# A change to a kernel

A Trainium2 kernel in Tile. Each change is traced through the code before it is run; then its result is given, and at the end why.

## The inputs

From the reference program:

~~~python
D_MODEL = 1024
BATCH = 1
SEQ = 512
DEPTH = 1
GRID_W = 64
CTX_LEN = 256
HEAD_DIM = 64
N_HEADS = 16
N_KV_HEADS = 4
GROUP = N_HEADS // N_KV_HEADS
ATTN_W = N_HEADS * HEAD_DIM
KV_W = N_KV_HEADS * HEAD_DIM
WINDOW = 128
ATTN_BLOCK = 128
ATTN_SCALE = HEAD_DIM ** -0.5
ROPE_BASE = 10000.0
ROPE_PAIRS = HEAD_DIM // 4
POOL_WINDOWS = (2, 4, 8, 16)
N_POOL_GROUPS = len(POOL_WINDOWS)
POOL_W = D_MODEL
POOL_GROUP_W = POOL_W // N_POOL_GROUPS
IN_W = ATTN_W + 2 * KV_W + POOL_W + 2 * D_MODEL
SPLIT_POINTS = (ATTN_W, ATTN_W + KV_W, ATTN_W + 2 * KV_W,
                ATTN_W + 2 * KV_W + POOL_W, ATTN_W + 2 * KV_W + POOL_W + D_MODEL)
N_EXPERTS = 32
TOP_K = 4
D_FF = D_MODEL
SWIGLU_ALPHA = 1.702
SWIGLU_LIMIT = 7.0
EXPERT_BLOCK = 128
NORM_EPS = 1e-5
NEG_INF = -1e30
kernel_name = 'hybrid_dit_gqa_pool_moe_block'
_drawn_inputs = setup_inputs
def setup_inputs(seed: int = 0) -> dict:
    key = jax.random.key(seed)
    ks = jax.random.split(key, 24)
    def nrm(k, shape, scale):
        return jax.random.normal(k, shape, jnp.float32) * scale
    D = D_MODEL
    return {
        'x': nrm(ks[0], (BATCH, SEQ, D), 1.0),
        'c': nrm(ks[1], (BATCH, D), 1.0),
        'ctx': nrm(ks[2], (BATCH, CTX_LEN, D), 1.0),
        'c_ctx': nrm(ks[3], (D,), 1.0),
        'w_ada': nrm(ks[4], (DEPTH, D, 6 * D), 0.5 * D ** -0.5),
        'b_ada': nrm(ks[5], (DEPTH, 6 * D), 0.02),
        'norm1_g': 1.0 + nrm(ks[6], (DEPTH, D), 0.02),
        'norm2_g': 1.0 + nrm(ks[7], (DEPTH, D), 0.02),
        'w_in': nrm(ks[8], (DEPTH, D, IN_W), D ** -0.5),
        'b_in': nrm(ks[9], (DEPTH, IN_W), 0.02),
        'attn_sink': nrm(ks[10], (DEPTH, N_HEADS), 0.5),
        'w_pool': nrm(ks[11], (DEPTH, N_POOL_GROUPS, POOL_GROUP_W, POOL_GROUP_W), POOL_GROUP_W ** -0.5),
        'pool_scale': 1.0 + nrm(ks[12], (DEPTH, POOL_W), 0.02),
        'w_attn_br': nrm(ks[13], (DEPTH, ATTN_W, D), ATTN_W ** -0.5),
        'w_pool_br': nrm(ks[14], (DEPTH, POOL_W, D), POOL_W ** -0.5),
        'w_out': nrm(ks[15], (DEPTH, D, D), D ** -0.5),
        'w_router': nrm(ks[16], (DEPTH, D, N_EXPERTS), D ** -0.5),
        'b_router': nrm(ks[17], (DEPTH, N_EXPERTS), 0.01),
        'w_gu': nrm(ks[18], (DEPTH, N_EXPERTS, D, 2 * D_FF), D ** -0.5),
        'b_gu': nrm(ks[19], (DEPTH, N_EXPERTS, 2 * D_FF), 0.02),
        'w_down': nrm(ks[20], (DEPTH, N_EXPERTS, D_FF, D), D_FF ** -0.5),
        'b_down': nrm(ks[21], (DEPTH, N_EXPERTS, D), 0.02),
        'final_g': 1.0 + nrm(ks[22], (D,), 0.02),
    }
def setup_inputs(seed=0):
    import zlib
    import numpy as np
    out = dict(_drawn_inputs(seed))
    spreads = {}
    factors = {'ctx': 3.335,
     'norm1_g': 8.0,
     'norm2_g': 19.682,
     'b_in': 6.552,
     'attn_sink': 8.0,
     'pool_scale': 7.963,
     'b_router': 48.84,
     'b_gu': 42.091,
     'b_down': 64.0,
     'final_g': 8.326}
    for name, (base, spread) in spreads.items():
        noise = np.random.default_rng([zlib.crc32(name.encode()), seed]).standard_normal(out[name].shape)
        drawn = base * np.exp(spread * noise) if base else spread * noise
        out[name] = __import__('jax').numpy.asarray(drawn.astype(out[name].dtype))
    for name, factor in factors.items():
        out[name] = (out[name] * factor).astype(out[name].dtype)
    return out
~~~

## The kernel

This version passes the check below. Parts that the changes do not touch are left out, as marked.

~~~python
from contextlib import ExitStack
import numpy as np
import concourse.bass as bass
import concourse.tile as tile
from concourse import mybir
from concourse._compat import with_exitstack
F32 = mybir.dt.float32
F32R = mybir.dt.float32r
BF = mybir.dt.bfloat16
I32 = mybir.dt.int32
U32 = mybir.dt.uint32
AF = mybir.ActivationFunctionType
ALU = mybir.AluOpType
AX = mybir.AxisListType
P = 128
D = 1024
L = 512
LC = 256
KT = D // P
NT = L // P
NTC = LC // P
HD = 64
NKV = 4
GRP = 4
SCALE = HD ** -0.5
EPS = 1e-5
NE = 32
TOPK = 4
LIMIT = 7.0
ALPHA = 1.702
BIG = 4096.0
NEG = -1e30
POOL_W = (2, 4, 8, 16)
PAD = 8
OQ, OK, OV, OU, OGA, OGP = 0, 1024, 1280, 1536, 2560, 3584
R_C, R_CC, R_N1, R_PS, R_BIN, R_BADA, R_END = 0, 8, 16, 24, 32, 68, 84
def shape_constants():
    pos = np.arange(L)
# ... lines 39 to 51 left out
        lo = np.clip(pos - w // 2, 0, L)
        hi = np.clip(pos + w // 2, 0, L)
# ... lines 54 to 56 left out
def body(ctx, tc, x, c, cx, c_ctx, w_ada, b_ada, norm1_g, norm2_g, w_in, b_in, attn_sink, w_pool,
# ... lines 58 to 60 left out
    dbg = dbg or {}
# ... lines 62 to 66 left out
    w_gu, b_gu, w_down, b_down = w_gu[0], b_gu[0], w_down[0], b_down[0]
    out = out[0]
    cp = ctx.enter_context(tc.tile_pool(name="cp", bufs=1))
    sp = ctx.enter_context(tc.tile_pool(name="sp", bufs=1))
    wk = ctx.enter_context(tc.tile_pool(name="wk", bufs=1))
    ps = ctx.enter_context(tc.tile_pool(name="ps", bufs=1, space=bass.MemoryType.PSUM))
    dp = ctx.enter_context(tc.tile_pool(name="dp", bufs=1, space=bass.MemoryType.DRAM))
    def slot(i, shape, dt, name):
        return sp.tile(shape, dt, tag=f"s{i}", name=name)
    wac = {"i": 0}
    def wa(shape, dt, name, i=None):
        if i is None:
            i = wac["i"] % 2
            wac["i"] += 1
        return wk.tile(shape, dt, tag=f"wa{i}", bufs=1, name=name)
    def wb(shape, dt, name):
        return wk.tile(shape, dt, tag="wb", bufs=5, name=name)
    def small(shape, dt, name, bufs=4):
        return wk.tile(shape, dt, tag=f"sm_{name}", bufs=bufs, name=name)
    def ps_s(name):
        return ps.tile([P, 1024], F32, tag="S", bufs=2, name=name)
    def ps_b(tag, name):
        return ps.tile([P, 512], F32, tag=tag, bufs=2 if tag == "PT" else 1, name=name)
    rr = {"i": 0}
    def ps_any(name):
        rr["i"] += 1
        tag = ("PT", "PV", "PT", "PJ")[rr["i"] % 4]
        return ps_b(tag, name)
    def split(hi, lo, raw, eng="act"):
        if eng == "act":
            act.copy(hi, raw)
        elif eng == "pool":
            pool.tensor_copy(hi, raw)
        else:
            dve.tensor_copy(hi, raw)
        dve.tensor_sub(lo, raw, hi.bitcast(F32))
    def mm3(o, lh, ll, rh, rl, n, last=True, first=True):
        k = 0
        for i in range(n):
            for a, b in ((lh, rh), (ll, rh), (lh, rl)):
                pe.matmul(o, a(i), b(i), start=first and k == 0, stop=last and k == 3 * n - 1)
                k += 1
    jp = cp.tile([P, P], I32, name="jp")
    pool.iota(jp, pattern=[[1, P]], base=0, channel_multiplier=-1)
    ident = cp.tile([P, P], F32, name="ident")
    dve.tensor_scalar(ident, jp, 0.0, None, op0=ALU.is_equal)
# ... lines 113 to 119 left out
        src = x if i < 2 else cx
# ... lines 121 to 124 left out
    col = cp.tile([P, R_END], F32, name="col")
    act.copy(col, pv[:, :R_END])
    sil = cp.tile([P, KT, 2], F32, name="sil")
    sg = cp.tile([P, 2 * KT], F32, name="sg")
# ... lines 129 to 131 left out
    ss = cp.tile([P, 6], F32, name="ss")
    rs = cp.tile([P, 6], F32, name="rs")
    half = cp.tile([P, 6], F32, name="half")
    pool.memset(half, -0.5)
    def rsqrt(o, s, n, nm):
        v = small([P, 6], F32, "rv", 2)
        t = small([P, 6], F32, "rt", 2)
        dve.tensor_scalar(v[:, :n], s, 1.0 / D, EPS, op0=ALU.mult, op1=ALU.add)
        pool.tensor_tensor(o, v[:, :n], half[:, :n], op=ALU.pow)
        dve.tensor_mul(t[:, :n], o, o)
        dve.tensor_mul(t[:, :n], t[:, :n], v[:, :n])
        dve.tensor_scalar(t[:, :n], t[:, :n], -0.5, 1.5, op0=ALU.mult, op1=ALU.add)
        dve.tensor_mul(o, o, t[:, :n])
# ... lines 145 to 154 left out
    def hxa(v):
        return lambda k: hx[v][k // 4][:, k % 4, :]
    mod = cp.tile([P, 16, 2], F32, name="mod")
    sca = cp.tile([P, KT, 2], F32, name="sca")
# ... lines 159 to 198 left out
    RD = (9, 10)
    def load_w(src, name):
        raw = slot(RD[ring["r"] % len(RD)], [P, KT, 256], F32, name)
        ring["r"] += 1
        nc.sync.dma_start(raw, src.rearrange("(k p) n -> p k n", p=P))
        return raw
    def hw(shape, dt, name):
        return wk.tile(shape, dt, tag="hw", bufs=4, name=name)
    def halves(raw, m, eng="act"):
        hi = hw([P, KT, P], F32R, "whi")
        lo = hw([P, KT, P], F32R, "wlo")
        split(hi, lo, raw[:, :, m * P:(m + 1) * P], eng)
        return (lambda k: hi[:, k, :]), (lambda k: lo[:, k, :])
    identb = cp.tile([P, P], BF, name="identb")
    pool.tensor_copy(identb, ident)
    mprev = cp.tile([P, P], BF, name="mprev")
    dve.tensor_scalar(mprev, jp, 0.0, NEG, op0=ALU.is_lt, op1=ALU.mult)
    mnext = cp.tile([P, P], BF, name="mnext")
    dve.tensor_scalar(mnext, jp, 0.0, NEG, op0=ALU.is_gt, op1=ALU.mult)
    onesf = cp.tile([P, P], F32, name="onesf")
    pool.memset(onesf, 1.0)
    ones1 = onesf[0:1, :]
    sink = cp.tile([P, 16], F32, name="sink")
    nc.sync.dma_start(sink, bass.AP(tensor=attn_sink.tensor, offset=attn_sink.offset, ap=[[0, P], [1, 16]]))
    nsink = cp.tile([P, 16], F32, name="nsink")
# ... lines 224 to 227 left out
    bv = cp.tile([1, 256], F32, name="bv")
    nc.sync.dma_start(bv, b_in[0:1, OV:OV + 256])
    swap = [(i + 16) % 32 for i in range(32)]
    def bcol(off, m):
        return col[:, R_BIN + off // P + m:R_BIN + off // P + m + 1]
    def roped(pt, off, m, nm):
        t = wb([P, L], F32, "rope_t")
        act.activation(t, pt, AF.Identity, bias=bcol(off, m), scale=1.0)
        t2 = wb([P, L], F32, "rope_s")
        dve.stream_shuffle(t2, t, swap)
        pool.tensor_mul(t, t, rope[:, 0:L])
        dve.tensor_mul(t2, t2, rope[:, L:])
        dve.tensor_add(t, t, t2)
        return t
# ... lines 242 to 244 left out
    raw = load_w(w_in[:, OK:OK + 256], "wk_")
    for m in range(2):
        wh, wl = halves(raw, m)
        pt = ps_s("kps")
# ... lines 249 to 264 left out
    raw = load_w(w_in[:, OV:OV + 256], "wv_")
    wh, wl = slot(6, [P, KT, 256], F32R, "wvh"), slot(7, [P, KT, 256], F32R, "wvl")
# ... lines 267 to 276 left out
        pt = ps_any("vps")
# ... lines 278 to 283 left out
        raw = load_w(w_in[:, OQ + g * 256:OQ + g * 256 + 256], "wq_")
# ... lines 285 to 297 left out
    def att_a(g, n, qs):
        lo_b, hi_b = max(n - 1, 0), min(n + 1, NT - 1)
        nl = hi_b - lo_b + 1
        W = LC + nl * P
# ... lines 302 to 305 left out
        for h in range(GRP):
            hd = GRP * g + h
            S = ps_s("S")
# ... lines 309 to 336 left out
    def att_b(g, n, prob, at):
# ... lines 338 to 340 left out
        for j in range(nk):
# ... lines 342 to 344 left out
            ph = wk.tile([P, L], F32R, tag="ph", bufs=3, name="ph")
            pl = wk.tile([P, L], F32R, tag="pl", bufs=3, name="pl")
# ... lines 347 to 351 left out
        tv = wk.tile([64, L], F32, tag="tv", bufs=1, name="tv")
        act.copy(tv, o[64:128, :])
        ot = wk.tile([P, 2, P], F32, tag="ot", bufs=1, name="ot")
# ... lines 355 to 360 left out
    def zip_run(a, b):
        res = None
        live = [t for t in (a, b) if t is not None]
        while live:
            for t in list(live):
                try:
                    r = next(t)
                    if r is not None:
                        res = r
                except StopIteration:
                    live.remove(t)
        return res
    gz = dp.tile([2 * KT, P, L], F32, name="gz")
    gst = {"raw": None}
    def gate_tile(i):
        off, m = (OGA, OGP)[i // KT], i % KT
        if m % 2 == 0:
            gst["raw"] = load_w(w_in[:, off + m * P:off + (m + 2) * P], "wg_")
        wh, wl = halves(gst["raw"], m % 2)
        pt = ps_b("PJ", "gps")
        mm3(pt, wh, wl, hxa(0), hxa(1), KT)
        z = wb([P, L], F32, "gzt")
        act.activation(z, pt, AF.Identity, bias=bcol(off, m), scale=1.0)
        nc.sync.dma_start(gz[i], z)
    at = []
# ... lines 386 to 398 left out
        nxt = zip_run(att_a(g, n, qcur) if u < 4 * NKV else None,
                      att_b(prev[0], prev[1], prob, at[prev[0]]) if prev else None)
# ... lines 401 to 411 left out
    if "at" in dbg:
        for g in range(NKV):
            nc.sync.dma_start(dbg["at"][g], at[g].bitcast(F32))
        return
    def bc_row(ap1d, n):
        return bass.AP(tensor=ap1d.tensor, offset=ap1d.offset, ap=[[0, P], [1, n]])
    inv = [slot(("17a", "17b")[i], [P, 2, L], F32, "inv") for i in range(2)]
# ... lines 419 to 422 left out
    for g, w in list(enumerate(POOL_W))[::-1]:
        raw = load_w(w_in[:, OU + g * 256:OU + (g + 1) * 256], "wu_")
        wpr = wk.tile([P, 2, 256], F32, tag="pl", bufs=3, name="wpr")
        nc.sync.dma_start(wpr, w_pool[g].rearrange("(k p) n -> p k n", p=P))
        wph = wk.tile([P, 2, 256], F32R, tag="ph", bufs=3, name="wph")
        wpl = wk.tile([P, 2, 256], F32R, tag="pl", bufs=3, name="wpl")
# ... lines 429 to 463 left out
    def hsel(tiles, v):
        return lambda k: tiles[k // 2][:, v, k % 2, :]
    rowb = [wa([P, 2, D], F32, f"rowb{i}") for i in range(2)]
    g1b, s2b, t2b, g2b = rowb[0][:, 0], rowb[0][:, 1], rowb[1][:, 0], rowb[1][:, 1]
    def ada_row(dst, part, cc):
        c0 = part * D + cc * 256
        raw = load_w(w_ada[:, c0:c0 + 256], "wada2")
        o = dst[:, cc * 256:(cc + 1) * 256]
        nc.sync.dma_start(o, bc_row(b_ada[0, c0:c0 + 256], 256))
        ac = wb([P, 256], F32, "adaacc")
        dve.tensor_scalar(ac, raw[:, 0, :], sil[:, 0, 0:1], None, op0=ALU.mult)
        for k in range(1, KT):
            dve.scalar_tensor_tensor(ac, raw[:, k, :], sil[:, k, 0:1], ac, op0=ALU.mult, op1=ALU.add)
        pt = ps_any("adaps")
        pe.matmul(pt[:, 0:256], onesf, ac, start=True, stop=True)
        dve.tensor_add(o, o, pt[:, 0:256])
    rows = [(g1b, 2), (s2b, 4), (t2b, 3), (g2b, 5)]
    mg0 = [slot(("17a", "17b")[v], [P, 2, L], F32R, f"mg0{v}") for v in range(2)]
    mg = [slot(18 + i, [P, 2, 2, L], F32R, f"mg{i}") for i in range(2)]
    mgx = [[wk.tile([P, L], F32R, tag=("ph", "pl")[v], bufs=3, name="mgx") for m in range(2)]
           for v in range(2)]
    def mga(k, v):
        if k < 2:
            return mg0[v][:, k, :]
        return mg[k // 2 - 1][:, v, k % 2, :] if k < 6 else mgx[v][k - 6]
    ga_t = [slot(i, [P, 4, L], F32, f"gatedA{i}") for i in range(2)]
    def branch(i0, wbr, src, cc, fin):
        raw = load_w(wbr[:, cc * 256:(cc + 1) * 256], "wbr_")
        for m in range(2):
            mm = 2 * cc + m
            sg_ = wb([P, L], F32, "sg")
            nc.sync.dma_start(sg_, gz[i0 + mm])
            act.activation(sg_, sg_, AF.Sigmoid)
            wh, wl = halves(raw, m)
            pt = ps_any("brps")
            mm3(pt, wh, wl, hsel(src, 0), hsel(src, 1), KT)
            fin(mm, pt, sg_)
    def fin_a(mm, pt, sg_):
        dve.tensor_mul(ga_t[mm // 4][:, mm % 4, :], pt, sg_)
    def fin_p(mm, pt, sg_):
        dve.tensor_mul(sg_, pt, sg_)
        pool.tensor_add(sg_, sg_, ga_t[mm // 4][:, mm % 4, :])
        split(mga(mm, 0), mga(mm, 1), sg_)
# ... lines 507 to 523 left out
    h2d = dp.tile([L, D], F32, name="h2d")
    x1d = dp.tile([L, D], F32, name="x1d")
    g2d = dp.tile([1, D], F32, name="g2d")
    acc = dp.tile([L + P, D], F32, name="acc")
# ... lines 528 to 530 left out
        raw = load_w(w_out[:, i * 256:(i + 1) * 256], "wo")
        hi = slot((2, 4, 6, 0)[i], [P, KT, 256], F32R, f"woh{i}")
        lo = slot((3, 5, 7, 1)[i], [P, KT, 256], F32R, f"wol{i}")
# ... lines 534 to 541 left out
    br = cp.tile([1, NE], F32, name="br")
    nc.sync.dma_start(br, b_router)
    bdn = hw([NE, D], F32, "bdn")
    nc.sync.dma_start(bdn, b_down)
    dve.tensor_scalar(s2b, s2b, 1.0, None, op0=ALU.add)
    nc.sync.dma_start(n2row, bc_row(norm2_g[0], D))
    dve.tensor_mul(s2b, s2b, n2row)
    iota32 = cp.tile([P, NE], F32, name="iota32")
    pool.iota(iota32, pattern=[[1, NE]], base=0, channel_multiplier=0, allow_small_or_imprecise_dtypes=True)
    iota128 = cp.tile([P, P], F32, name="iota128")
    pool.iota(iota128, pattern=[[1, P]], base=1, channel_multiplier=0, allow_small_or_imprecise_dtypes=True)
    slotc = cp.tile([P, 1], F32, name="slotc")
    pool.iota(slotc, pattern=[[0, 1]], base=L, channel_multiplier=1, allow_small_or_imprecise_dtypes=True)
    tokc = cp.tile([P, NT], F32, name="tokc")
    pool.iota(tokc, pattern=[[P, NT]], base=-int(BIG), channel_multiplier=1,
              allow_small_or_imprecise_dtypes=True)
    lstr = cp.tile([P, P], BF, name="lstr")
    dve.tensor_scalar(lstr, jp, 0.0, None, op0=ALU.is_gt)
    onesb = cp.tile([P, P], BF, name="onesb")
    pool.memset(onesb, 1.0)
    ct = cp.tile([P, NT, NE, 4], F32R, name="ct")
# ... lines 563 to 565 left out
    Mb = cp.tile([P, NT, NE], BF, name="Mb")
    G = cp.tile([P, NT, NE], F32, name="G")
    rank1 = cp.tile([P, NT, NE], F32, name="rank1")
    ss2 = cp.tile([P, NT], F32, name="ss2")
    rs2 = cp.tile([P, NT], F32, name="rs2")
# ... lines 571 to 574 left out
    for t in range(NT):
        ts = slice(t * P, (t + 1) * P)
        xh = slot(13 + t % 2, [P, 2, D], F32, "xh")
        x1, h2 = xh[:, 0], xh[:, 1]
        nc.sync.dma_start(x1, x[ts])
        for i in range(4):
# ... lines 581 to 584 left out
            dve.tensor_mul(h2[:, cs], pt[:, 0:256], g1b[:, cs])
            dve.tensor_add(x1[:, cs], x1[:, cs], h2[:, cs])
        nc.scalar.dma_start(x1d[ts], x1)
        act.activation(h2, x1, AF.Square, accum_out=ss2[:, t:t + 1])
        rsqrt(rs2[:, t:t + 1], ss2[:, t:t + 1], 1, f"n2_{t}")
        dve.scalar_tensor_tensor(h2, x1, rs2[:, t:t + 1], s2b, op0=ALU.mult, op1=ALU.mult)
# ... lines 591 to 634 left out
    if "h2" in dbg:
        nc.sync.dma_start(dbg["h2"], h2d)
        nc.sync.dma_start(dbg["x1"], x1d)
        nc.sync.dma_start(dbg["G"], G)
        nc.sync.dma_start(dbg["rank1"], rank1)
        return
    RS, HS, LS = (9, 10, 2, 3, 4, 5, 6, 7, "wa1", 16), (0, 1, 18), (19, 13, 14)
    mr = {"r": 0, "h": 0, "x": 0}
    def mload(src):
        i = RS[mr["r"] % len(RS)]
        raw = wa([P, 4, L], F32, "mw", 1) if i == "wa1" else slot(i, [P, 4, L], F32, "mw")
        mr["r"] += 1
        nc.sync.dma_start(raw, src)
        return raw
    def msplit(raw):
        hi = slot(HS[mr["h"] % len(HS)], [P, 4, L], F32R, "mwh")
        lo = slot(LS[mr["h"] % len(LS)], [P, 4, L], F32R, "mwl")
        mr["h"] += 1
        split(hi, lo, raw)
        return hi, lo
# ... lines 655 to 657 left out
    bgh = slot(15, [2 * NE, 2 * D], F32R, "bgh")
    act.copy(bgh, bgr)
    dve.tensor_sub(bgh[NE:2 * NE], bgr[NE:2 * NE], bgh[NE:2 * NE].bitcast(F32))
    selm = cp.tile([2 * NE, NE], F32R, name="selm")
    dve.tensor_add(selm, ident[0:2 * NE, 0:NE], ident[0:2 * NE, NE:2 * NE])
    xgb = [hw([P, D], F32, f"xgb{i}") for i in range(2)]
    for i in range(2):
        pool.memset(xgb[i], 0.0)
    def prep(e, dyn=None):
        oh = wk.tile([P, NT, P], F32R, tag="ph", bufs=3, name="oh")
        for t in range(NT):
            r = rank1[:, t, e:e + 1] if dyn is None else dyn[0][:, t:t + 1]
            pool.tensor_scalar(oh[:, t, :], iota128, r, None, op0=ALU.is_equal)
        sl = ps_b("PT", "slps")
        for t in range(NT):
            pe.matmul(sl[:, 0:4], oh[:, t, :], ct[:, t, e, :] if dyn is None else dyn[1][:, t, :],
                      start=t == 0, stop=t == NT - 1)
        ig = small([P, 1], I32, "ig")
        iscat = small([P, 1], I32, "iscat")
        gt = small([P, 1], F32, "gt")
        dve.tensor_scalar(ig, sl[:, 0:1], BIG, None, op0=ALU.add)
        dve.tensor_scalar(iscat, sl[:, 0:1], BIG, slotc, op0=ALU.add, op1=ALU.min)
        dve.reduce_sum(gt, sl[:, 1:3], axis=AX.X)
        xg = xgb[mr["x"] % 2]
        mr["x"] += 1
        pool.indirect_dma_start(out=xg, out_offset=None, in_=h2d,
                                in_offset=bass.IndirectOffsetOnAxis(ap=ig[:, :1], axis=0),
                                bounds_check=L - 1, oob_is_err=False)
        xT = wa([P, 2, KT, P], F32R, "xT", 0)
        for i in range(2):
            pt = ps_b("PT", "xTps")
            for k in range(4):
                pe.transpose(pt[:, k * P:(k + 1) * P], xg[:, (4 * i + k) * P:(4 * i + k + 1) * P], ident)
            p3 = pt.rearrange("p (k s) -> p k s", k=4)
            split(xT[:, 0, 4 * i:4 * i + 4, :], xT[:, 1, 4 * i:4 * i + 4, :], p3)
        return xT, iscat, gt
    def up_gate(xT, bias_mm, wsrc):
        aT = [slot(("17a", "17b")[v], [P, KT, P], F32R, f"aT{v}") for v in range(2)]
        for j in range(2):
            gu = ps_s("gu")
            for s in range(2):
                bias_mm(gu[:, s * L:(s + 1) * L], s * D + j * L)
            for kh in range(2):
                for s in range(2):
                    raw = mload(wsrc(kh, s * D + j * L))
                    wh, wl = msplit(raw)
                    o = gu[:, s * L:(s + 1) * L]
                    for k in range(4):
                        kk = 4 * kh + k
                        for a, b in ((0, wh), (1, wh), (0, wl)):
                            pe.matmul(o, xT[:, a, kk, :], b[:, k, :], start=False,
                                      stop=kk == KT - 1 and b is wl)
            gm = wb([P, L], F32, "gm")
            dve.tensor_scalar(gm, gu[:, 0:L], LIMIT, None, op0=ALU.min)
            sgm = wb([P, L], F32, "sgm")
            act.activation(sgm, gm, AF.Sigmoid, scale=ALPHA)
            ln = wb([P, L], F32, "ln")
            dve.tensor_scalar(ln, gu[:, L:2 * L], LIMIT, -LIMIT, op0=ALU.min, op1=ALU.max)
            dve.scalar_tensor_tensor(ln, ln, 1.0, gm, op0=ALU.add, op1=ALU.mult)
            av = wk.tile([P, L], F32, tag="tv", bufs=1, name="av")
            dve.tensor_mul(av, ln, sgm)
            pt = ps_b("PT", "aTps")
            for k in range(4):
                pe.transpose(pt[:, k * P:(k + 1) * P], av[:, k * P:(k + 1) * P], ident)
            p3 = pt.rearrange("p (k s) -> p k s", k=4)
            split(aT[0][:, 4 * j:4 * j + 4, :], aT[1][:, 4 * j:4 * j + 4, :], p3)
        return aT
    def down(aT, gt, iscat, wsrc):
        y = hw([P, D], F32, "y")
        os_ = [ps_b(("PV", "PJ")[n], "dn") for n in range(2)]
        for kh in range(2):
            for n in range(2):
                wh, wl = msplit(mload(wsrc(kh, n * L)))
                for k in range(4):
                    kk = 4 * kh + k
                    for a, b in ((0, wh), (1, wh), (0, wl)):
                        pe.matmul(os_[n], aT[a][:, kk, :], b[:, k, :],
                                  start=kk == 0 and a == 0 and b is wh,
                                  stop=kk == KT - 1 and b is wl)
        for n in range(2):
            act.activation(y[:, n * L:(n + 1) * L], os_[n], AF.Copy, scale=gt)
        pool.indirect_dma_start(out=acc, out_offset=bass.IndirectOffsetOnAxis(ap=iscat[:, :1], axis=0),
                                in_=y, in_offset=None, compute_op=ALU.add)
    gT = wk.tile([NE, L], F32, tag="pl", bufs=3, name="gT")
    pt = ps_b("PT", "gTps")
# ... lines 743 to 745 left out
    ab = slot(13, [P, 2, D], F32, "ab")
    ab2 = slot(14, [P, 2, D], F32, "ab2")
    for t in range(NT):
        a = (ab, ab2)[t // 2][:, t % 2, :]
        for i in range(2):
            pt = ps_any("abps")
            pe.matmul(pt, gT[:, t * P:(t + 1) * P], bdn[:, i * L:(i + 1) * L], start=True, stop=True)
            act.copy(a[:, i * L:(i + 1) * L], pt)
        nc.scalar.dma_start(acc[t * P:(t + 1) * P], a)
    def static_srcs(e):
        def bias_mm(o, c0):
            pe.matmul(o, selm[:, e:e + 1].to_broadcast([2 * NE, P]), bgh[:, c0:c0 + L], start=True,
                      stop=False)
        def gsrc(kh, c0):
            return w_gu[e, kh * 512:(kh + 1) * 512, c0:c0 + L].rearrange("(k p) n -> p k n", p=P)
        def dsrc(kh, c0):
            return w_down[e, kh * 512:(kh + 1) * 512, c0:c0 + L].rearrange("(k p) n -> p k n", p=P)
        return bias_mm, gsrc, dsrc
    nxt = prep(0)
    for e in range(NE):
        xT, iscat, gt = nxt
        bias_mm, gsrc, dsrc = static_srcs(e)
        aT = up_gate(xT, bias_mm, gsrc)
        if e + 1 < NE:
            nxt = prep(e + 1)
        down(aT, gt, iscat, dsrc)
    rb3 = wb([P, 3, NE, NT], F32, "rb3")
    for b in range(3):
        dve.tensor_scalar(rb3[:, b], rank1.rearrange("p t e -> p e t"), -float(P * (b + 1)), None,
                          op0=ALU.add)
    pt = ps_b("PJ", "cnt")
    for t in range(NT):
        pe.matmul(pt[:, 0:NE], onesb, Mb[:, t, :], start=t == 0, stop=t == NT - 1)
    mxc = small([P, 4], F32, "mxc", 1)
    dve.reduce_max(mxc[:, 0:1], pt[:, 0:NE], axis=AX.X)
    for b in range(3):
        dve.tensor_scalar(mxc[:, b + 1:b + 2], mxc[:, 0:1], P * (b + 1) + 0.5, float(NE), op0=ALU.is_gt,
                          op1=ALU.mult)
    trip = small([P, 2], F32, "trip", 1)
    dve.reduce_sum(trip[:, 0:1], mxc[:, 1:4], axis=AX.X)
    tripi = small([P, 1], I32, "tripi", 1)
    dve.tensor_copy(tripi, trip[:, 0:1])
    n_over = nc.values_load(tripi[0:1, 0:1], min_val=0, max_val=3 * NE)
    with tc.For_i(0, n_over, 1) as it:
        e = it % NE
        brow = slot(15, [1, 2 * D], F32, "brow")
        nc.sync.dma_start(brow, b_gu[bass.ds(e, 1), :])
        dr = wb([P, NT], F32, "dr")
        dve.tensor_copy(dr, rb3.rearrange("p b e t -> p (b e) t")[:, bass.ds(it, 1), :])
        dc = wb([P, NT, 4], F32R, "dc")
        dve.tensor_copy(dc, ctf[:, :, bass.ds(e, 1), :])
        def dbias(o, c0):
            pe.matmul(o, ones1, brow[:, c0:c0 + L], start=True, stop=False)
        def dgsrc(kh, c0):
            return w_gu[bass.ds(e, 1), kh * 512:(kh + 1) * 512, c0:c0 + L].rearrange(
                "o (k p) n -> p (o k) n", p=P)
        def ddsrc(kh, c0):
            return w_down[bass.ds(e, 1), kh * 512:(kh + 1) * 512, c0:c0 + L].rearrange(
                "o (k p) n -> p (o k) n", p=P)
        xT, iscat, gt = prep(None, dyn=(dr, dc))
        aT = up_gate(xT, dbias, dgsrc)
        down(aT, gt, iscat, ddsrc)
    gfr = slot(18, [P, 2, D], F32, "gfr")
    g2r, fgr = gfr[:, 0], gfr[:, 1]
    nc.sync.dma_start(g2r, bc_row(g2d[0], D))
    nc.sync.dma_start(fgr, bc_row(final_g, D))
    ss3 = cp.tile([P, NT], F32, name="ss3")
    rs3 = cp.tile([P, NT], F32, name="rs3")
    for t in range(NT):
        ts = slice(t * P, (t + 1) * P)
        fx = slot((0, 1, 2, 3)[t], [P, 2, D], F32, "fx")
        nc.sync.dma_start(fx[:, 0], x1d[ts])
        nc.sync.dma_start(fx[:, 1], acc[ts])
        dve.tensor_mul(fx[:, 1], fx[:, 1], g2r)
        dve.tensor_add(fx[:, 0], fx[:, 0], fx[:, 1])
# ... lines 821 to 824 left out
_INS = ['x', 'c', 'ctx', 'c_ctx', 'w_ada', 'b_ada', 'norm1_g', 'norm2_g', 'w_in', 'b_in', 'attn_sink',
        'w_pool', 'pool_scale', 'w_attn_br', 'w_pool_br', 'w_out', 'w_router', 'b_router', 'w_gu', 'b_gu',
        'w_down', 'b_down', 'final_g']
_OUTS = [((1, L, D), 'float32')]
def kernel(**inputs):
# ... lines 830 to 835 left out
    for name, a in named:
        arrays[f"in_{name}_dram"] = a
        args.append(nc.dram_tensor(f"in_{name}_dram", a.shape, mybir.dt.from_np(a.dtype),
                                   kind="ExternalInput").ap())
    for i, (shape, dtype) in enumerate(_OUTS):
        dt = mybir.dt.from_np(np.dtype(dtype))
        args.append(nc.dram_tensor(f"out_{i}_dram", shape, dt, kind="ExternalOutput").ap())
# ... lines 843 to 847 left out
~~~

## The check

Each version is built for the chip and then run in the instruction-level simulator with its race detector on. The run must end, and the outputs must be finite and agree with the reference within bounds. A version can fail by a data race, a semaphore race, a deadlock, NaN or inf, wrong values, a read of memory that it has not written, or a refusal by the build. The simulator fills memory that was never written with NaN and refuses most reads of bytes that still belong to an earlier tile. Tile gives a tile its slot at its first write; tiles of one tag take their slots in the order in which the code first writes them, while other ready work may be reordered; a deadlock over slots is found when the kernel is built. The race detector takes semaphore waits and drains, with what follows from them, as order. Queue order serves between TensorE's matmuls and transposes, except in the row-tile case below; on another engine it does not order a compute instruction's write after an earlier compute instruction's read, whatever the distance. It also counts as data races, when nothing orders them, two engines on one PSUM bank and 32-partition quadrant, reads included; two matmuls from different row tiles of one tiling mode into one bank and quadrant; and two Pool instructions in which different Q7 cores both read or both write the same 16 partitions, the cores being counted from each operand's start partition. A wait on an engine's compute instruction covers its earlier compute instructions. Most reads of SBUF or PSUM bytes last written under another tensor's name are refused, padding included.

## Change 1, to the kernel above

~~~diff
--- before.py
+++ after.py
@@ -26,6 +26,9 @@
 EPS = 1e-5
 NE = 32
 TOPK = 4
+CAP = 96
+NBL = -(-L // CAP) - 1
+MAXB = L * TOPK // CAP
 LIMIT = 7.0
 ALPHA = 1.702
 BIG = 4096.0
@@ -225,7 +228,7 @@
     rope = slot("17a", [P, 2 * L], F32, "rope")
     vc = slot("17b", [P, NTC, NKV, P], F32R, "vc")
     nc.sync.dma_start(rope, rope_t)
-    bv = cp.tile([1, 256], F32, name="bv")
+    bv = wk.tile([1, 256], F32, tag="tv", bufs=1, name="bv")
     nc.sync.dma_start(bv, b_in[0:1, OV:OV + 256])
     swap = [(i + 16) % 32 for i in range(32)]
     def bcol(off, m):
@@ -522,7 +525,6 @@
             nc.sync.dma_start(dbg["rowb"][i], rowb[i])
         return
     h2d = dp.tile([L, D], F32, name="h2d")
-    x1d = dp.tile([L, D], F32, name="x1d")
     g2d = dp.tile([1, D], F32, name="g2d")
     acc = dp.tile([L + P, D], F32, name="acc")
     nc.scalar.dma_start(g2d, g2b[0:1, :])
@@ -552,6 +554,8 @@
     pool.iota(iota128, pattern=[[1, P]], base=1, channel_multiplier=0, allow_small_or_imprecise_dtypes=True)
     slotc = cp.tile([P, 1], F32, name="slotc")
     pool.iota(slotc, pattern=[[0, 1]], base=L, channel_multiplier=1, allow_small_or_imprecise_dtypes=True)
+    pcol = cp.tile([NE, 1], F32, name="pcol")
+    pool.iota(pcol, pattern=[[0, 1]], base=0, channel_multiplier=1, allow_small_or_imprecise_dtypes=True)
     tokc = cp.tile([P, NT], F32, name="tokc")
     pool.iota(tokc, pattern=[[P, NT]], base=-int(BIG), channel_multiplier=1,
               allow_small_or_imprecise_dtypes=True)
@@ -584,7 +588,7 @@
                 lambda k: wsh[i][:, k, :], lambda k: ws[i][:, k, :], KT)
             dve.tensor_mul(h2[:, cs], pt[:, 0:256], g1b[:, cs])
             dve.tensor_add(x1[:, cs], x1[:, cs], h2[:, cs])
-        nc.scalar.dma_start(x1d[ts], x1)
+        nc.scalar.dma_start(acc[ts], x1)
         act.activation(h2, x1, AF.Square, accum_out=ss2[:, t:t + 1])
         rsqrt(rs2[:, t:t + 1], ss2[:, t:t + 1], 1, f"n2_{t}")
         dve.scalar_tensor_tensor(h2, x1, rs2[:, t:t + 1], s2b, op0=ALU.mult, op1=ALU.mult)
@@ -634,11 +638,11 @@
         dve.tensor_sub(ct[:, t, :, 2], G[:, t, :], ctf[:, t, :, 1])
     if "h2" in dbg:
         nc.sync.dma_start(dbg["h2"], h2d)
-        nc.sync.dma_start(dbg["x1"], x1d)
+        nc.sync.dma_start(dbg["x1"], acc[0:L])
         nc.sync.dma_start(dbg["G"], G)
         nc.sync.dma_start(dbg["rank1"], rank1)
         return
-    RS, HS, LS = (9, 10, 2, 3, 4, 5, 6, 7, "wa1", 16), (0, 1, 18), (19, 13, 14)
+    RS, HS, LS = (9, 10, 2, 3, 4, 5, 6, "wa1"), (0, 1, 18, 7), (19, 13, 14, 16)
     mr = {"r": 0, "h": 0, "x": 0}
     def mload(src):
         i = RS[mr["r"] % len(RS)]
@@ -662,162 +666,274 @@
     dve.tensor_add(selm, ident[0:2 * NE, 0:NE], ident[0:2 * NE, NE:2 * NE])
     xgb = [hw([P, D], F32, f"xgb{i}") for i in range(2)]
     for i in range(2):
-        pool.memset(xgb[i], 0.0)
-    def prep(e, dyn=None):
-        oh = wk.tile([P, NT, P], F32R, tag="ph", bufs=3, name="oh")
+        pool.memset(xgb[i][0:CAP], 0.0)
+    g2r = hw([P, D], F32, "g2r")
+    nc.sync.dma_start(g2r, bc_row(g2d[0], D))
+    def prep_oh(e, dyn=None):
+        oh = wk.tile([P, NT, CAP], F32R, tag="ph", bufs=3, name="oh")
         for t in range(NT):
             r = rank1[:, t, e:e + 1] if dyn is None else dyn[0][:, t:t + 1]
-            pool.tensor_scalar(oh[:, t, :], iota128, r, None, op0=ALU.is_equal)
+            pool.tensor_scalar(oh[:, t, :], iota128[:, 0:CAP], r, None, op0=ALU.is_equal)
+        return oh
+    def prep_gather(oh, e, dyn=None):
         sl = ps_b("PT", "slps")
         for t in range(NT):
-            pe.matmul(sl[:, 0:4], oh[:, t, :], ct[:, t, e, :] if dyn is None else dyn[1][:, t, :],
+            pe.matmul(sl[0:CAP, 0:4], oh[:, t, :], ct[:, t, e, :] if dyn is None else dyn[1][:, t, :],
                       start=t == 0, stop=t == NT - 1)
-        ig = small([P, 1], I32, "ig")
-        iscat = small([P, 1], I32, "iscat")
-        gt = small([P, 1], F32, "gt")
-        dve.tensor_scalar(ig, sl[:, 0:1], BIG, None, op0=ALU.add)
-        dve.tensor_scalar(iscat, sl[:, 0:1], BIG, slotc, op0=ALU.add, op1=ALU.min)
-        dve.reduce_sum(gt, sl[:, 1:3], axis=AX.X)
-        xg = xgb[mr["x"] % 2]
+        ig = small([P, 1], I32, "ig")[0:CAP]
+        iscat = small([P, 1], I32, "iscat")[0:CAP]
+        gt = small([P, 1], F32, "gt")[0:CAP]
+        dve.tensor_scalar(ig, sl[0:CAP, 0:1], BIG, None, op0=ALU.add)
+        dve.tensor_scalar(iscat, sl[0:CAP, 0:1], BIG, slotc[0:CAP], op0=ALU.add, op1=ALU.min)
+        dve.reduce_sum(gt, sl[0:CAP, 1:3], axis=AX.X)
+        xg = xgb[mr["x"] % 2][0:CAP]
         mr["x"] += 1
         pool.indirect_dma_start(out=xg, out_offset=None, in_=h2d,
-                                in_offset=bass.IndirectOffsetOnAxis(ap=ig[:, :1], axis=0),
+                                in_offset=bass.IndirectOffsetOnAxis(ap=ig, axis=0),
                                 bounds_check=L - 1, oob_is_err=False)
-        xT = wa([P, 2, KT, P], F32R, "xT", 0)
-        for i in range(2):
-            pt = ps_b("PT", "xTps")
-            for k in range(4):
-                pe.transpose(pt[:, k * P:(k + 1) * P], xg[:, (4 * i + k) * P:(4 * i + k + 1) * P], ident)
-            p3 = pt.rearrange("p (k s) -> p k s", k=4)
-            split(xT[:, 0, 4 * i:4 * i + 4, :], xT[:, 1, 4 * i:4 * i + 4, :], p3)
-        return xT, iscat, gt
-    def up_gate(xT, bias_mm, wsrc):
-        aT = [slot(("17a", "17b")[v], [P, KT, P], F32R, f"aT{v}") for v in range(2)]
-        for j in range(2):
-            gu = ps_s("gu")
-            for s in range(2):
-                bias_mm(gu[:, s * L:(s + 1) * L], s * D + j * L)
-            for kh in range(2):
-                for s in range(2):
-                    raw = mload(wsrc(kh, s * D + j * L))
-                    wh, wl = msplit(raw)
-                    o = gu[:, s * L:(s + 1) * L]
-                    for k in range(4):
-                        kk = 4 * kh + k
-                        for a, b in ((0, wh), (1, wh), (0, wl)):
-                            pe.matmul(o, xT[:, a, kk, :], b[:, k, :], start=False,
-                                      stop=kk == KT - 1 and b is wl)
-            gm = wb([P, L], F32, "gm")
-            dve.tensor_scalar(gm, gu[:, 0:L], LIMIT, None, op0=ALU.min)
-            sgm = wb([P, L], F32, "sgm")
-            act.activation(sgm, gm, AF.Sigmoid, scale=ALPHA)
-            ln = wb([P, L], F32, "ln")
-            dve.tensor_scalar(ln, gu[:, L:2 * L], LIMIT, -LIMIT, op0=ALU.min, op1=ALU.max)
-            dve.scalar_tensor_tensor(ln, ln, 1.0, gm, op0=ALU.add, op1=ALU.mult)
-            av = wk.tile([P, L], F32, tag="tv", bufs=1, name="av")
-            dve.tensor_mul(av, ln, sgm)
-            pt = ps_b("PT", "aTps")
-            for k in range(4):
-                pe.transpose(pt[:, k * P:(k + 1) * P], av[:, k * P:(k + 1) * P], ident)
-            p3 = pt.rearrange("p (k s) -> p k s", k=4)
-            split(aT[0][:, 4 * j:4 * j + 4, :], aT[1][:, 4 * j:4 * j + 4, :], p3)
-        return aT
-    def down(aT, gt, iscat, wsrc):
-        y = hw([P, D], F32, "y")
-        os_ = [ps_b(("PV", "PJ")[n], "dn") for n in range(2)]
-        for kh in range(2):
-            for n in range(2):
-                wh, wl = msplit(mload(wsrc(kh, n * L)))
-                for k in range(4):
-                    kk = 4 * kh + k
-                    for a, b in ((0, wh), (1, wh), (0, wl)):
-                        pe.matmul(os_[n], aT[a][:, kk, :], b[:, k, :],
-                                  start=kk == 0 and a == 0 and b is wh,
-                                  stop=kk == KT - 1 and b is wl)
-        for n in range(2):
-            act.activation(y[:, n * L:(n + 1) * L], os_[n], AF.Copy, scale=gt)
-        pool.indirect_dma_start(out=acc, out_offset=bass.IndirectOffsetOnAxis(ap=iscat[:, :1], axis=0),
+        return xg, iscat, gt
+    def trans_split(src, hi, lo):
+        pt = ps_b("PT", "trps")
+        for k in range(4):
+            pe.transpose(pt[:, k * CAP:(k + 1) * CAP], src[:, k * P:(k + 1) * P], ident[0:CAP, 0:CAP])
+        split(hi, lo, pt[:, 0:4 * CAP].rearrange("p (k s) -> p k s", k=4))
+    def prep_x(xg, i, xT):
+        ks = slice(4 * i, 4 * i + 4)
+        trans_split(xg[:, i * L:(i + 1) * L], xT[:, 0, ks, :], xT[:, 1, ks, :])
+    def new_xT():
+        return wa([P, 2, KT, CAP], F32R, "xT", 0)
+    def new_aT(j):
+        return slot(("17a", "17b")[j], [P, 2, 4, CAP], F32R, f"aT{j}")
+    def mm_chunk(o, lhs, kh, w, first, last):
+        wh, wl = w
+        for k in range(4):
+            kk = 4 * kh + k
+            for a, b in ((0, wh), (1, wh), (0, wl)):
+                pe.matmul(o, lhs(a, kk), b[:, k, :], start=first and k == 0 and a == 0 and b is wh,
+                          stop=last and k == 3 and b is wl)
+    def scatter(y, iscat):
+        pool.indirect_dma_start(out=acc, out_offset=bass.IndirectOffsetOnAxis(ap=iscat, axis=0),
                                 in_=y, in_offset=None, compute_op=ALU.add)
     gT = wk.tile([NE, L], F32, tag="pl", bufs=3, name="gT")
     pt = ps_b("PT", "gTps")
     for t in range(NT):
         pe.transpose(pt[0:NE, t * P:(t + 1) * P], G[:, t, :], ident)
     act.copy(gT, pt[0:NE, :])
-    ab = slot(13, [P, 2, D], F32, "ab")
-    ab2 = slot(14, [P, 2, D], F32, "ab2")
+    idt = cp.tile([P, NT], I32, name="idt")
+    pool.iota(idt, pattern=[[P, NT]], base=0, channel_multiplier=1)
+    def f_ab(t):
+        a = hw([P, D], F32, "y")
+        for i in range(2):
+            pt = ps_b("PT", "abps")
+            pe.matmul(pt, gT[:, t * P:(t + 1) * P], bdn[:, i * L:(i + 1) * L], start=True, stop=True)
+            dve.tensor_mul(a[:, i * L:(i + 1) * L], pt, g2r[:, i * L:(i + 1) * L])
+        scatter(a, idt[:, t:t + 1])
+    def chunk_src(e, kind, j, kh):
+        if kind == "d":
+            src, c0 = w_down, j * L
+        else:
+            src, c0 = w_gu, (D if kind == "l" else 0) + j * L
+        rows = slice(kh * 512, (kh + 1) * 512)
+        if isinstance(e, int):
+            return src[e, rows, c0:c0 + L].rearrange("(k p) n -> p k n", p=P)
+        return src[bass.ds(e, 1), rows, c0:c0 + L].rearrange("o (k p) n -> p (o k) n", p=P)
+    def sbias(e):
+        def f(o, c0):
+            pe.matmul(o, selm[:, e:e + 1].to_broadcast([2 * NE, CAP]), bgh[:, c0:c0 + L], start=True,
+                      stop=False)
+        return f
+    def chunk_mm(st, kind, j, kh, w):
+        if kind == "d":
+            if kh == 0 and j == 0:
+                st["dn"] = [ps_b(("PV", "PJ")[q], "dn")[0:CAP] for q in range(2)]
+            mm_chunk(st["dn"][j], lambda a, kk: st["aT"][kh][:, a, kk - 4 * kh, :], kh, w, kh == 0, kh == 1)
+            return
+        if kh == 0:
+            st[kind] = ps_s("gu")[0:CAP, 0:L]
+            st["bias"](st[kind], (D if kind == "l" else 0) + j * L)
+        mm_chunk(st[kind], lambda a, kk: st["xT"][:, a, kk, :], kh, w, False, kh == 1)
+    def f_gm(st):
+        st["gm"] = wb([P, L], F32, "gm")[0:CAP]
+        dve.tensor_scalar(st["gm"], st["g"], LIMIT, None, op0=ALU.min)
+    def f_sgm(st):
+        st["sgm"] = wb([P, L], F32, "sgm")[0:CAP]
+        act.activation(st["sgm"], st["gm"], AF.Sigmoid, scale=ALPHA)
+    def f_gs(st):
+        dve.tensor_mul(st["gm"], st["gm"], st["sgm"])
+    def f_av(st):
+        ln = wb([P, L], F32, "ln")[0:CAP]
+        dve.tensor_scalar(ln, st["l"], LIMIT, -LIMIT, op0=ALU.min, op1=ALU.max)
+        st["av"] = wk.tile([P, L], F32, tag="tv", bufs=1, name="av")[0:CAP]
+        dve.scalar_tensor_tensor(st["av"], ln, 1.0, st["gm"], op0=ALU.add, op1=ALU.mult)
+    def f_aT(st, j):
+        if j == 0:
+            st["aT"] = [None, None]
+        st["aT"][j] = new_aT(j)
+        trans_split(st["av"], st["aT"][j][:, 0], st["aT"][j][:, 1])
+    def f_y(st, n):
+        if n == 0:
+            st["y"] = hw([P, D], F32, "y")[0:CAP]
+        cs = slice(n * L, (n + 1) * L)
+        dve.scalar_tensor_tensor(st["y"][:, cs], st["dn"][n], st["gt"], g2r[0:CAP, cs], op0=ALU.mult,
+                                 op1=ALU.mult)
+        if n == 1:
+            scatter(st["y"], st["iscat"])
+    def f_gather(e):
+        st = ST[e]
+        st["xg"], st["iscat"], st["gt"] = prep_gather(st.pop("oh"), e)
+    def f_oh(e):
+        ST[e]["oh"] = prep_oh(e)
+    def f_x(st, i):
+        if i == 0:
+            st["xT"] = new_xT()
+        prep_x(st["xg"], i, st["xT"])
+    lst = cp.tile([P, 2, MAXB], F32, name="lst")
+    lsti = cp.tile([1, MAXB + 1], I32, name="lsti")
+    def f_list():
+        pt = ps_b("PT", "cnt")
+        for t in range(NT):
+            pe.matmul(pt[0:NE, 0:1], Mb[:, t, :], onesb[:, 0:1], start=t == 0, stop=t == NT - 1)
+        lw = wb([NE, P], F32, "lw")
+        cnt, nb, stt = (lw[:, i:i + 1] for i in range(3))
+        fl = lw[:, 3:3 + NBL]
+        d_, oh_ = lw[:, 16:16 + MAXB], lw[:, 40:40 + MAXB]
+        v_ = lw[:, 64:64 + 2 * MAXB].rearrange("p (a b) -> p a b", a=2)
+        dve.tensor_copy(cnt, pt[0:NE, 0:1])
+        dve.tensor_scalar(fl, iota32[0:NE, 1:NBL + 1], float(CAP), None, op0=ALU.mult)
+        dve.tensor_scalar(fl, fl, cnt, None, op0=ALU.is_lt)
+        dve.reduce_sum(nb, fl, axis=AX.X)
+        nbb = small([NE, 1], BF, "nbb", 1)
+        dve.tensor_copy(nbb, nb)
+        ps_ = ps_b("PT", "lstps")
+        pe.matmul(ps_[0:NE, 0:1], lstr[0:NE, 0:NE], nbb, start=True, stop=True)
+        ps2 = ps_b("PT", "novps")
+        pe.matmul(ps2[0:1, 0:1], nbb, onesb[0:NE, 0:1], start=True, stop=True)
+        dve.tensor_copy(stt, ps_[0:NE, 0:1])
+        dve.tensor_copy(lsti[:, MAXB:MAXB + 1], ps2[0:1, 0:1])
+        dve.tensor_scalar(d_, iota32[0:NE, 0:MAXB], stt, None, op0=ALU.subtract)
+        dve.tensor_scalar(oh_, d_, nb, None, op0=ALU.is_lt)
+        dve.scalar_tensor_tensor(oh_, d_, 0.0, oh_, op0=ALU.is_ge, op1=ALU.mult)
+        dve.tensor_scalar(v_[:, 0], oh_, pcol, None, op0=ALU.mult)
+        dve.tensor_scalar(d_, d_, 1.0, float(CAP), op0=ALU.add, op1=ALU.mult)
+        dve.tensor_mul(v_[:, 1], d_, oh_)
+        pt = ps_b("PT", "lst2")
+        pe.matmul(pt[:, 0:2 * MAXB], onesf[0:NE, :], v_.rearrange("p a b -> p (a b)"), start=True, stop=True)
+        dve.tensor_copy(lst.rearrange("p a b -> p (a b)"), pt[:, 0:2 * MAXB])
+        dve.tensor_copy(lsti[:, 0:MAXB], pt[0:1, 0:MAXB])
+    GU = [(kind, j, kh) for j in range(2) for kind in "gl" for kh in range(2)]
+    DN = [("d", n, kh) for kh in range(2) for n in range(2)]
+    ST = [dict(bias=sbias(e)) for e in range(NE)]
+    chunks = []
+    for e in range(NE + 1):
+        if e < NE:
+            chunks += [(e,) + s_ for s_ in GU[0:2]]
+        if e > 0:
+            chunks += [(e - 1,) + s_ for s_ in DN[2:4]]
+        if e < NE:
+            chunks += [(e,) + s_ for s_ in GU[2:8] + DN[0:2]]
+    raws, spl = {}, {}
+    def do_load(c):
+        if c < len(chunks):
+            raws[c] = mload(chunk_src(*chunks[c]))
+    def do_hi(c):
+        if c < len(chunks):
+            raw = raws.pop(c)
+            hi = slot(HS[mr["h"] % len(HS)], [P, 4, L], F32R, "mwh")
+            lo = slot(LS[mr["h"] % len(LS)], [P, 4, L], F32R, "mwl")
+            mr["h"] += 1
+            act.copy(hi, raw)
+            spl[c] = (hi, lo, raw)
+    def do_lo(c):
+        if c < len(chunks):
+            hi, lo, raw = spl[c]
+            dve.tensor_sub(lo, raw, hi.bitcast(F32))
+    due = {}
+    def at(c, fn, *a):
+        due.setdefault(c, []).append((fn, a))
+    base = 0
+    for e in range(NE):
+        st, n = ST[e], base
+        w = 2 if e else 0
+        pos = lambda s_: n + s_ - (0 if s_ < 2 else 2 - w)
+        nx = pos(12)
+        at(pos(2 if e else 4), f_gm, st), at(pos(2 if e else 4), f_sgm, st), at(pos(3 if e else 5), f_gs, st)
+        at(pos(6), f_av, st), at(pos(8), f_aT, st, 0)
+        at(pos(8), f_gm, st), at(pos(8), f_sgm, st), at(pos(9), f_gs, st)
+        at(pos(10), f_av, st)
+        last = e == NE - 1
+        at(nx, f_aT, st, 1)
+        at(nx + (1 if last else 3), f_y, st, 0), at(nx + (2 if last else 4), f_y, st, 1)
+        if not last:
+            at(pos(10), f_x, ST[e + 1], 0), at(pos(11), f_x, ST[e + 1], 1)
+        if e + 2 < NE:
+            at(pos(4), f_oh, e + 2), at(pos(7), f_gather, e + 2)
+        base = nx
     for t in range(NT):
-        a = (ab, ab2)[t // 2][:, t % 2, :]
+        at(20 + 12 * t, f_ab, t)
+    at(73, f_list)
+    LR, LS_ = len(RS), len(HS) - 1
+    with tc.manual_schedule():
+        for c in range(LR):
+            do_load(c)
+        for e in range(2):
+            f_oh(e)
+            f_gather(e)
+        for c in range(LS_):
+            do_hi(c)
+            do_lo(c)
+            do_load(c + LR)
         for i in range(2):
-            pt = ps_any("abps")
-            pe.matmul(pt, gT[:, t * P:(t + 1) * P], bdn[:, i * L:(i + 1) * L], start=True, stop=True)
-            act.copy(a[:, i * L:(i + 1) * L], pt)
-        nc.scalar.dma_start(acc[t * P:(t + 1) * P], a)
-    def static_srcs(e):
-        def bias_mm(o, c0):
-            pe.matmul(o, selm[:, e:e + 1].to_broadcast([2 * NE, P]), bgh[:, c0:c0 + L], start=True,
-                      stop=False)
-        def gsrc(kh, c0):
-            return w_gu[e, kh * 512:(kh + 1) * 512, c0:c0 + L].rearrange("(k p) n -> p k n", p=P)
-        def dsrc(kh, c0):
-            return w_down[e, kh * 512:(kh + 1) * 512, c0:c0 + L].rearrange("(k p) n -> p k n", p=P)
-        return bias_mm, gsrc, dsrc
-    nxt = prep(0)
-    for e in range(NE):
-        xT, iscat, gt = nxt
-        bias_mm, gsrc, dsrc = static_srcs(e)
-        aT = up_gate(xT, bias_mm, gsrc)
-        if e + 1 < NE:
-            nxt = prep(e + 1)
-        down(aT, gt, iscat, dsrc)
-    rb3 = wb([P, 3, NE, NT], F32, "rb3")
-    for b in range(3):
-        dve.tensor_scalar(rb3[:, b], rank1.rearrange("p t e -> p e t"), -float(P * (b + 1)), None,
-                          op0=ALU.add)
-    pt = ps_b("PJ", "cnt")
-    for t in range(NT):
-        pe.matmul(pt[:, 0:NE], onesb, Mb[:, t, :], start=t == 0, stop=t == NT - 1)
-    mxc = small([P, 4], F32, "mxc", 1)
-    dve.reduce_max(mxc[:, 0:1], pt[:, 0:NE], axis=AX.X)
-    for b in range(3):
-        dve.tensor_scalar(mxc[:, b + 1:b + 2], mxc[:, 0:1], P * (b + 1) + 0.5, float(NE), op0=ALU.is_gt,
-                          op1=ALU.mult)
-    trip = small([P, 2], F32, "trip", 1)
-    dve.reduce_sum(trip[:, 0:1], mxc[:, 1:4], axis=AX.X)
-    tripi = small([P, 1], I32, "tripi", 1)
-    dve.tensor_copy(tripi, trip[:, 0:1])
-    n_over = nc.values_load(tripi[0:1, 0:1], min_val=0, max_val=3 * NE)
+            f_x(ST[0], i)
+        for c in range(len(chunks) + 1):
+            do_hi(c + LS_)
+            fs = due.pop(c, [])
+            for fn, a in fs:
+                if fn is f_gm:
+                    fn(*a)
+            do_lo(c + LS_)
+            do_load(c + LS_ + LR)
+            for fn, a in fs:
+                if fn is not f_gm:
+                    fn(*a)
+            if c < len(chunks):
+                e, kind, j, kh = chunks[c]
+                chunk_mm(ST[e], kind, j, kh, spl.pop(c)[0:2])
+    n_over = nc.values_load(lsti[0:1, MAXB:MAXB + 1], min_val=0, max_val=MAXB)
+    fgr = slot(18, [P, D], F32, "fgr")
+    nc.sync.dma_start(fgr, bc_row(final_g, D))
+    HS, LS = HS[0:2], LS[0:2]
     with tc.For_i(0, n_over, 1) as it:
-        e = it % NE
+        e = nc.values_load(lsti[0:1, bass.ds(it, 1)], min_val=0, max_val=NE - 1)
         brow = slot(15, [1, 2 * D], F32, "brow")
         nc.sync.dma_start(brow, b_gu[bass.ds(e, 1), :])
         dr = wb([P, NT], F32, "dr")
-        dve.tensor_copy(dr, rb3.rearrange("p b e t -> p (b e) t")[:, bass.ds(it, 1), :])
+        thr = wb([P, 1], F32, "thr")
+        dve.tensor_copy(thr, lst[:, 1, bass.ds(it, 1)])
+        dve.tensor_copy(dr, rank1.rearrange("p t e -> p e t")[:, bass.ds(e, 1), :])
+        dve.tensor_scalar(dr, dr, thr, None, op0=ALU.subtract)
         dc = wb([P, NT, 4], F32R, "dc")
         dve.tensor_copy(dc, ctf[:, :, bass.ds(e, 1), :])
         def dbias(o, c0):
-            pe.matmul(o, ones1, brow[:, c0:c0 + L], start=True, stop=False)
-        def dgsrc(kh, c0):
-            return w_gu[bass.ds(e, 1), kh * 512:(kh + 1) * 512, c0:c0 + L].rearrange(
-                "o (k p) n -> p (o k) n", p=P)
-        def ddsrc(kh, c0):
-            return w_down[bass.ds(e, 1), kh * 512:(kh + 1) * 512, c0:c0 + L].rearrange(
-                "o (k p) n -> p (o k) n", p=P)
-        xT, iscat, gt = prep(None, dyn=(dr, dc))
-        aT = up_gate(xT, dbias, dgsrc)
-        down(aT, gt, iscat, ddsrc)
-    gfr = slot(18, [P, 2, D], F32, "gfr")
-    g2r, fgr = gfr[:, 0], gfr[:, 1]
-    nc.sync.dma_start(g2r, bc_row(g2d[0], D))
-    nc.sync.dma_start(fgr, bc_row(final_g, D))
+            pe.matmul(o, ones1[:, 0:CAP], brow[:, c0:c0 + L], start=True, stop=False)
+        xg, iscat, gt = prep_gather(prep_oh(None, (dr, dc)), None, (dr, dc))
+        xT = new_xT()
+        for i in range(2):
+            prep_x(xg, i, xT)
+        st = dict(xT=xT, iscat=iscat, gt=gt, bias=dbias)
+        for kind, j, kh in GU + DN:
+            chunk_mm(st, kind, j, kh, msplit(mload(chunk_src(e, kind, j, kh))))
+            if kind == "g" and kh == 1:
+                f_gm(st), f_sgm(st), f_gs(st)
+            if kind == "l" and kh == 1:
+                f_av(st), f_aT(st, j)
+            if kind == "d" and kh == 1:
+                f_y(st, j)
     ss3 = cp.tile([P, NT], F32, name="ss3")
     rs3 = cp.tile([P, NT], F32, name="rs3")
     for t in range(NT):
         ts = slice(t * P, (t + 1) * P)
-        fx = slot((0, 1, 2, 3)[t], [P, 2, D], F32, "fx")
-        nc.sync.dma_start(fx[:, 0], x1d[ts])
-        nc.sync.dma_start(fx[:, 1], acc[ts])
-        dve.tensor_mul(fx[:, 1], fx[:, 1], g2r)
-        dve.tensor_add(fx[:, 0], fx[:, 0], fx[:, 1])
+        fx = slot((7, 16, 1, 14)[t], [P, 2, D], F32, "fx")
+        nc.sync.dma_start(fx[:, 0], acc[ts])
         act.activation(fx[:, 1], fx[:, 0], AF.Square, accum_out=ss3[:, t:t + 1])
         rsqrt(rs3[:, t:t + 1], ss3[:, t:t + 1], 1, "fin")
         dve.scalar_tensor_tensor(fx[:, 0], fx[:, 0], rs3[:, t:t + 1], fgr, op0=ALU.mult, op1=ALU.mult)
~~~

### Trace

1. Hunks in order.
 - Constants: CAP=96, NBL=-(-512//96)-1=5, MAXB=2048//96=21.
 - `bv` moves from pool cp to tag "tv" (bufs=1).
 - DRAM tile `x1d` goes; x1 is stored into `acc[ts]`.
 - `pcol` [32,1] iota is added.
 - RS shrinks to 8 slots, HS and LS grow to 4 each (7 moves to HS, 16 to LS).
 - `xgb` is zeroed on 96 partitions; `g2r = hw([P, D], F32, "g2r")` is new in tag "hw".
 - Expert code is cut to 96 rows and into pieces (`prep_oh`, `prep_gather`, `f_*`), run by a `due` table inside `tc.manual_schedule()`; the b_down term becomes `f_ab`, scattered into acc.
 - `f_list` builds the overflow list; the dynamic loop reads `lst` and `lsti`.
 - The tail reads acc only, with fx in slots 7, 16, 1, 14.

2. `bv` in "tv": [1,256] F32 is 1 KiB beside the 2 KiB `tv`. It is the first tile of that tag, and it holds the V bias, written by the DMA on the next line. Its readers are in the left-out V projection lines, ahead of the first `tv` of att_b. Nothing printed reads it later. Closed, with the left-out readers noted.

3. Chunk positions. Expert 0 has 10 chunks: GU0,1 at 0,1; GU2..7 at 2..7; DN0,1 at 8,9. `pos(12)` for e=0 is 0+12-2=10, the base of expert 1. Expert 1 holds GU0,1 at 10,11, DN2,3 of expert 0 at 12,13, GU2..7 at 14..19, DN0,1 at 20,21. For e=31 the base is 10+30*12=370 and nx=382; the chunks number 384, and the last `f_y` is due at 384, which `range(len(chunks) + 1)` reaches. Closed.

4. Weight rings in issue order. At trip c, `do_hi(c+3)` takes the HS slot of chunk c-1, whose matmuls were issued at trip c-1. The same holds for LS. `do_load(c+11)` takes the RS slot of chunk c+3, whose last reader, `do_lo(c+3)`, was issued just before. First trip: c=0 splits chunk 3, loads chunk 11 over raw 3. Last: indices past 383 do nothing. No wait points forward.

5. PSUM tag "S", two buffers: for a middle expert at base n, g at n, l at n+4, g at n+6, l at n+8. The third reuses the first, read by `f_gm` at n+2; the fourth reuses the second, read by `f_av` at n+6. PV and PJ are rewritten at DN0/DN1 (n+10, n+11) after `f_y` at n+3 and n+4. Banks: 4+2+1+1=8. Closed.

6. `xT` (wa0) is rewritten at pos(10), after GU7 at pos(9) read the old one. aT[1] is made at nx, before DN2 at nx+2. `tv` holds av from pos(6) to `f_aT` at pos(8), then from pos(10) to nx. "wb" has five buffers; gm from n+2 is last read at n+6, and the sixth tile after it comes at n+10. `iscat` of expert e is made at e-2 and read by the scatter at nx+4; four buffers hold it. All backward.

7. Tag "hw", `bufs=4`. Which tiles are live when `manual_schedule` begins? In code order:
 - `bdn = hw([NE, D], F32, "bdn")`, written by the DMA from b_down.
 - `xgb = [hw(...) for i in range(2)]`, two tiles, written by the memsets.
 - `g2r = hw([P, D], F32, "g2r")`, written by the DMA from g2d.
 That is four tiles in four slots. Earlier whi/wlo tiles can all be finished with and it is still four.

8. xgb[0] and xgb[1] are gather targets for the experts in turn, and xgb[0] also for the overflow loop. `g2r` is read by each `f_y`, the loop's included. `bdn` is read in `f_ab`: `pe.matmul(pt, gT[:, t * P:(t + 1) * P], bdn[:, i * L:(i + 1) * L], ...)`. The due table places it by `at(20 + 12 * t, f_ab, t)`: trips 20, 32, 44, 56. So the first of the four to be released is bdn, and only after trip 56's matmuls.

9. Who asks for the fifth? `f_y` does `st["y"] = hw([P, D], F32, "y")[0:CAP]`. For expert 0, nx=10 and `at(nx + (1 if last else 3), f_y, st, 0)` gives trip 13. Its first write is the `dve.scalar_tensor_tensor(st["y"][:, cs], ...)`. At that moment bdn, xgb[0], xgb[1] and g2r hold all the slots. The write waits for bdn's release, and bdn's readers come 7 to 43 trips later in the code.

10. Could the readers of bdn run ahead and free it? `manual_schedule` suggests code order, which forbids it. Supposing it did not: `f_ab(t)` writes its product into `a = hw([P, D], F32, "y")`, another tile of the same tag, first written after the y of trip 13 by tag order. Its PT tiles are emptied only by `dve.tensor_mul(a[...], pt, g2r[...])`. There are 2 PT buffers and 8 bdn matmuls, so the last ones need evacuations that need hw slots behind y(0). The wait closes on itself either way.

11. Check against the constant of the earlier kernel: there bdn, xgb[0], xgb[1] and the first y filled four slots, and all bdn matmuls stood before the expert loop, with their results in slots 13 and 14, so bdn's slot became free for the second y. The change adds g2r to the tag and moves bdn's last read beyond y's first write. No diff line changes `hw`'s `bufs=4` or bdn's tag, and the hunk offset at line 552 (+2 = 3-1) leaves no unseen edit before it. The suspicion stands.

12. `f_list`: lw columns 0..2, 3..8, 16..37, 40..61, 64..106 are disjoint within 128. `lstr[p,i]` is 1 for i>p, so the matmul gives the exclusive prefix of nb. The block total is at most sum (cnt-1)/96, under 21. The thresholds are (d+1)*96, up to 480, small integers. Values look right.

13. Accumulation: acc rows 0..511 now start as x1; `f_ab` adds g2*b_down terms through `idt`, and y carries g2 too, so the tail needs no x1d. The dump rows 512 upward are never read at the end. The DVE products take one PSUM input and SBUF partners at partition 0, which is legal under the Trainium skill's PSUM page.

14. Weighing: values, rings, PSUM and small tiles close. Tag "hw" does not: five live tiles against four slots, certain on every schedule, because y of expert 0 (trip 13) waits on bdn, whose readers (trips 20 to 56) sit behind it. The forecast is a slot deadlock found when the kernel is built, before any simulated value matters.

Verdict before the run: it deadlocks (chance of passing: 5 in 100).

### Result

The version deadlocked.

~~~text
DeadlockException: Deadlock detected!
Tile y_6000 (needed by I-6001, InstTensorScalarPtr from kernel.py::777) is waiting for a slot of tag 'hw' of pool 'wk' (bufs=4); all of that tag's slots are held by bdn_4833, g2r_5574, xgb0_5570, xgb1_5571.
Tile mw_6019 (needed by I-6020, InstDMACopy from kernel.py::651) is waiting for a slot of tag 's10' of pool 'sp' (bufs=1); all of that tag's slots are held by mw_5824.
Tile mwh_6118 (needed by I-6120, InstTensorCopy from kernel.py::844) is waiting for a slot of tag 's1' of pool 'sp' (bufs=1); all of that tag's slots are held by mwh_6015.
If the tiles on a line above must be live at the same time, raise bufs= for their tag or give some of them another tag.
  line 959, in kernel: with tile.TileContext(nc) as tc:
~~~

## Trying a fix

Steps 7 to 10 found this fault: `y_6000`, expert 0's y at trip 13, waits in 'hw' (bufs=4) for a slot that `bdn_4833`, `g2r_5574`, `xgb0_5570` or `xgb1_5571` holds. The waits of `mw_6019` and `mwh_6118` follow from that blocked DVE write.

~~~diff
--- before.py
+++ after.py
@@ -544,6 +544,4 @@
     br = cp.tile([1, NE], F32, name="br")
     nc.sync.dma_start(br, b_router)
-    bdn = hw([NE, D], F32, "bdn")
-    nc.sync.dma_start(bdn, b_down)
     dve.tensor_scalar(s2b, s2b, 1.0, None, op0=ALU.add)
     nc.sync.dma_start(n2row, bc_row(norm2_g[0], D))
@@ -720,4 +718,7 @@
         pe.transpose(pt[0:NE, t * P:(t + 1) * P], G[:, t, :], ident)
     act.copy(gT, pt[0:NE, :])
+    bdn = [wk.tile([NE, L], F32, tag="pl", bufs=3, name=f"bdn{i}") for i in range(2)]
+    for i in range(2):
+        nc.sync.dma_start(bdn[i], b_down[:, i * L:(i + 1) * L])
     idt = cp.tile([P, NT], I32, name="idt")
     pool.iota(idt, pattern=[[P, NT]], base=0, channel_multiplier=1)
@@ -726,5 +727,5 @@
         for i in range(2):
             pt = ps_b("PT", "abps")
-            pe.matmul(pt, gT[:, t * P:(t + 1) * P], bdn[:, i * L:(i + 1) * L], start=True, stop=True)
+            pe.matmul(pt, gT[:, t * P:(t + 1) * P], bdn[i], start=True, stop=True)
             dve.tensor_mul(a[:, i * L:(i + 1) * L], pt, g2r[:, i * L:(i + 1) * L])
         scatter(a, idt[:, t:t + 1])
~~~

Tag "hw" then holds xgb0, xgb1 and g2r, and its fourth slot serves y and the `f_ab` tiles, whose lives at trips 13-14, 20, 25-26 and so on never overlap. `gT` and the two 2 KiB halves of bdn fill the three buffers of "pl", free once the mgx readers end, so no space is added. Risks are a left-out reader of bdn, a left-out holder of "pl", and a later fault in the overflow loop or the values that the build stop hid. Chance of passing: 77 in 100.

The patched version passed the check.

The run confirms that the build now orders every instruction and that the check's inputs give right outputs; the patched version was not run on a chip. The patch cures the fault for the check and keeps `g2r` and the spread `f_ab`. It gives up the early load of `bdn`, now issued after `gT`. That "pl" is free then rests partly on left-out lines, as the forecast admits. No other printed place needs mending.

## Why change 1 failed

Tiles of one tag are first written in the order of the code, and a tile past the tag's `bufs` waits until an earlier one has had its last read. If that read cannot run until the waiting write has run, whether through a fixed order or through other work that it needs, no order satisfies both. The rule of first writes comes from the check's description; the message gives the slot count and the holders.

The original kernel read `bdn` completely before the expert loop and loaded `g2r` after it, outside `hw`.

On a chip. The build stops while the instructions are being ordered, so no program exists and nothing reaches a chip.

The trace in hindsight. The forecast of the deadlock was right, and steps 7 to 9 decided it. Step 6 is false in "the sixth tile after it comes at n+10": that `ln` is the fifth after `gm`. Step 12 is false in "3..8, 16..37, 40..61, 64..106": the columns are 3..7, 16..36, 40..60 and 64..105. Its "under 21" is also false: at least four experts are used, so the bound is 2044/96=21.29, and 21 blocks are reachable, which `MAXB` just holds. Step 2 rested on left-out readers; step 10's "suggests code order" was a guess about the builder, backed by a second argument. The failing run left the values of steps 12 and 13 untested; the patched version's pass supports them only for the check's inputs.

To carry over. When a change adds a long-lived tile to a shared tag or moves a tile's last read into a later schedule, count the tiles live at each new tile's first write against `bufs`, and check that some holder's last read can run without waiting, directly or through other tiles, for that write. Where the schedule may not be reordered, that read must also come earlier in the code if it is on the write's own engine, or if work ahead of it on its engine waits for that write.
